# A change to a kernel

A Trainium2 kernel in Tile. Each change is traced through the code before it is run; then its result is given, and at the end why.

## The inputs

From the reference program:

~~~python
D_MODEL = 1024
BATCH = 1
SEQ = 256
DEPTH = 1
HEAD_DIM = 64
N_HEADS_FOX = 8
N_HEADS_MOBA = 8
FOX_WIDTH = N_HEADS_FOX * HEAD_DIM
MOBA_WIDTH = N_HEADS_MOBA * HEAD_DIM
MIX_WIDTH = FOX_WIDTH + MOBA_WIDTH
IN_WIDTH = 3 * FOX_WIDTH + 3 * MOBA_WIDTH + N_HEADS_FOX
Q_BLOCK = 128
MOBA_BLOCK = 256
MOBA_TOPK = 3
MOBA_Q_CHUNK = 64
NUM_BUCKETS = 32
MAX_DISTANCE = 128
N_EXPERTS = 32
TOP_K = 4
D_EXPERT = D_MODEL
SWIGLU_LIMIT = 7.0
SWIGLU_ALPHA = 1.702
EXPERT_ROW_BLOCK = 128
RMS_EPS = 1e-6
D_FF = 2816
F_GROUPS = 4
F_GROUP_CH = 128
F_WIDTH = F_GROUPS * F_GROUP_CH
DA_HEADS = 4
DA_HEAD_DIM = 64
DA_V_DIM = 2 * DA_HEAD_DIM
QK_WIDTH = DA_HEADS * 2 * DA_HEAD_DIM
V_WIDTH = DA_HEADS * DA_V_DIM
GATE_WIDTH = 2 * D_MODEL
IN_WIDTH_2 = F_WIDTH + 2 * QK_WIDTH + V_WIDTH + GATE_WIDTH
REL_BUCKETS = 32
REL_MAX_DIST = 128
NORM_EPS = 1e-6
SUBLN_EPS = 1e-5
_drawn_inputs = setup_inputs
def setup_inputs(seed=0):
    out = dict(first_inputs(seed))
    for name, value in second_inputs(seed + 1).items():
        if name != "x":
            out[name + "_2"] = value
    return out
def setup_inputs(seed=0):
    import zlib
    import numpy as np
    out = dict(_drawn_inputs(seed))
    spreads = {}
    factors = {'g_post_ffn': 3.39,
     'b_router': 2.841,
     'b_gate_up': 8.0,
     'b_down': 8.0,
     'ffn1_norm_2': 6.884,
     'mix_norm_2': 4.402,
     'lambda_q2_2': 37.52,
     'lambda_k2_2': 200.0,
     'subln_g_2': 179.325,
     'ffn2_norm_2': 29.562,
     'final_norm_2': 22.516,
     'rel_bias_2': 7.101,
     'lambda_k1_2': 4.118}
    for name, (base, spread) in spreads.items():
        noise = np.random.default_rng([zlib.crc32(name.encode()), seed]).standard_normal(out[name].shape)
        drawn = base * np.exp(spread * noise) if base else spread * noise
        out[name] = jnp.asarray(drawn.astype(out[name].dtype))
    for name, factor in factors.items():
        out[name] = (out[name] * factor).astype(out[name].dtype)
    return out
~~~

## The kernel

This version passes the check below. Parts that the changes do not touch are left out, as marked.

~~~python
import numpy as np
from contextlib import ExitStack
import concourse.bass as bass
import concourse.tile as tile
from concourse import mybir
import concourse._compat as _compat
def _quiet(msg, *args, **kwargs):
    pass
_compat.warn_once_per_call_stack = _quiet
_compat.log.warn_once_per_call_stack = _quiet
try:
    bass.log.warn_once_per_call_stack = _quiet
except Exception:
    pass
F32 = mybir.dt.float32
F32R = mybir.dt.float32r
BF = mybir.dt.bfloat16
I32 = mybir.dt.int32
U8 = mybir.dt.uint8
AF = mybir.ActivationFunctionType
OP = mybir.AluOpType
ET = mybir.EngineType
PSUM = bass.MemoryType.PSUM
AX = mybir.AxisListType
T, D, KD = 256, 1024, 8
NE, SL = 32, 64
FF, NFF = 2816, 22
RING = 6
NEG = -1.0e30
BIG = 1.0e6
_V = {}
# ... lines 32 to 38 left out
NVEC = _n
def _consts():
    p = np.arange(128)
    ident = np.eye(128)
    ones = np.ones((128, 128))
    iota = np.tile(np.arange(64), 2)[None, :] + np.zeros((128, 1))
# ... lines 45 to 74 left out
BID_THR = [1, 2, 3, 4, 5, 6, 7, 8, 12, 16, 23, 32, 46, 64, 91]
OVERFLOW_IFS = True
def build(tc, A, out, dbg=None):
# ... lines 78 to 81 left out
    keep = ctx.enter_context(tc.tile_pool(name="keep", bufs=1))
    rings = []
    def open_ring(n):
        cm = tc.tile_pool(name=f"ring{len(rings)}", bufs=n, reuse_waits="tile")
        rings.append({"cm": cm, "pool": cm.__enter__(), "cap": n, "live": []})
    def close_ring():
        rings.pop()["cm"].__exit__(None, None, None)
    open_ring(4)
    open_ring(RING - 4)
    dram = ctx.enter_context(tc.tile_pool(name="scratch", bufs=1, space=bass.MemoryType.DRAM))
    def dump(name, t):
        if name in dbg:
            nc.sync.dma_start(dbg[name], t)
    xT = keep.tile([128, KD, T], F32, name="xT")
    vecs = keep.tile([128, NVEC], F32, name="vecs")
    c1 = keep.tile([128, 416], F32, name="c1")
    nc.sync.dma_start(vecs, A["vecs"])
    nc.sync.dma_start(c1, A["c1"])
    ident, ones, iota, sel3 = c1[:, 0:128], c1[:, 128:256], c1[:, 256:384], c1[:, 384:416]
    def V(name, j=None):
        a, b = _V[name]
        return vecs[:, a:b] if j is None else vecs[:, a + j:a + j + 1]
    plan = []
    def add(key, src, cols=4096, parts=128):
        plan.append((key, src, cols, parts))
# ... lines 107 to 125 left out
    def plan_ffn(n):
        for c in range(11):
            add((n, "gu", c), A[n + "_gu"][c])
            if c % 2 == 0:
                k0 = 2 * c
                nk = min(4, NFF - k0)
                add((n, "dn", c // 2), A[n + "_wd"][128 * k0:128 * (k0 + nk), :].rearrange("(k p) f -> p k f", p=128),
                    1024 * nk)
# ... lines 134 to 144 left out
    tiles = {}
    state = {"issued": 0, "done": set()}
    first2 = index["ffn1", "gu", 0]
    def fill():
        while state["issued"] < len(plan):
# ... lines 150 to 163 left out
            t = rg["pool"].tile([128, 4096], F32, name="ring")
# ... lines 165 to 170 left out
    def chunk(key):
        return tiles[index[key]]
    def release(key):
        i = index[key]
        tiles.pop(i)
        state["done"].add(i)
        fill()
    def split(pool, src, shape, tag, bufs, pattern=None):
        hi = pool.tile(shape, F32R, name=tag + "h", bufs=bufs)
        lo = pool.tile(shape, F32R, name=tag + "l", bufs=bufs)
        nc.scalar.activation(hi, src, AF.Copy)
        nc.vector.tensor_tensor(lo, src, hi.bitcast(F32), op=OP.subtract)
        return hi, lo
    class Stream:
        def __init__(self, pool, pieces, bufs):
            self.pool, self.pieces, self.bufs = pool, pieces, bufs
            self.made, self.used, self.t = 0, 0, {}
        def _make(self, n):
            while self.made < min(n, len(self.pieces)):
# ... lines 190 to 193 left out
                hi = self.pool.tile([128, 512], F32R, name="wh", bufs=self.bufs)
                lo = self.pool.tile([128, 512], F32R, name="wl", bufs=self.bufs)
# ... lines 196 to 206 left out
        def get(self):
            self._make(self.used + 1)
            self.used += 1
            return self.t.pop(self.used - 1)
        def ahead(self, n=None):
            self._make(self.used + (n or self.bufs - 1))
    def cols(key, kk=KD, tiles_=4):
        out_ = []
        for j in range(tiles_):
            for h in range(kk // 4):
                out_.append((key, lambda c, j=j, h=h: c.rearrange("p (k n) -> p k n", k=kk)[
                    :, 4 * h:4 * h + 4, 128 * j:128 * j + 128], j == tiles_ - 1 and h == kk // 4 - 1))
        return out_
    def krows(key, nk, n=512):
        m = n // 512
        return [(key, lambda c, i=i: c[:, 512 * i:512 * i + 512], i == nk * m - 1) for i in range(nk * m)]
    def mm3(o, wh, wl, mh, ml, start, stop):
        nc.tensor.matmul(o, lhsT=wh, rhs=mh, start=start, stop=False, skip_group_check=True)
        nc.tensor.matmul(o, lhsT=wh, rhs=ml, start=False, stop=False, skip_group_check=True)
        nc.tensor.matmul(o, lhsT=wl, rhs=mh, start=False, stop=stop, skip_group_check=True)
    def rstd_of(pool, ps_sum, n, eps, newton, tags=("rsv", "rsr")):
        v = pool.tile([128, T], F32, name=tags[0], bufs=1)
        nc.vector.tensor_scalar(v, ps_sum, 1.0 / n, eps, op0=OP.mult, op1=OP.add)
        r = pool.tile([128, T], F32, name=tags[1], bufs=1)
        nc.scalar.activation(r, v, AF.Ln)
        nc.scalar.activation(r, r, AF.Exp, scale=-0.5)
        if newton:
            a = pool.tile([128, T], F32, name="sq", bufs=3)
            nc.vector.scalar_tensor_tensor(a, r, -0.5, v, op0=OP.mult, op1=OP.mult)
            nc.vector.tensor_mul(a, a, r)
            nc.vector.scalar_tensor_tensor(r, a, 1.5, r, op0=OP.add, op1=OP.mult)
        return r
    LNEXP = "natural_log_exp_and_others"
    nc.scalar.preload_act_table_set(LNEXP)
    fa = ExitStack()
    pa = fa.enter_context(tc.tile_pool(name="pa", bufs=1, side="right"))
    ps = fa.enter_context(tc.tile_pool(name="psa", bufs=2, space=PSUM))
    c2 = pa.tile([128, 1036], F32, name="c2")
    mask, tri, strict = c2[:, 0:256], c2[:, 256:768], c2[:, 768:896]
    sel16, ab, flip = c2[:, 896:904], c2[:, 904:908], c2[:, 908:1036]
    oh = pa.tile([32, 384], F32, name="st", bufs=2)
    rb = pa.tile([32, 8], F32, name="rb")
    wr = keep.tile([128, KD, NE], F32, name="wr")
    wf = pa.tile([128, KD, 128], F32, name="vb")
    nc.gpsimd.memset(wf, 0.0)
    nc.sync.dma_start(xT, A["xT"])
    def small():
        for i in range(2):
            nc.sync.dma_start(wf[:, :, 8 * i:8 * i + 8], A["win_f"])
        nc.sync.dma_start(c2, A["c2"][:, 0:1036])
        nc.sync.dma_start(oh, A["c2"][0:32, 1036:1420])
        nc.sync.dma_start(rb, A["rel_bias"])
        nc.sync.dma_start(wr, A["w_router"].rearrange("(k p) e -> p k e", p=128))
    state["small"] = small
    fill()
    cs32 = pa.tile([128, KD, 32], F32, name="cs32")
    nc.vector.memset(cs32, 0.0)
    sg = pa.tile([128, KD], F32, name="sg")
# ... lines 265 to 268 left out
    def sumsq_tile(pool, pst, src, k, n=KD, eng="act"):
        sq = pool.tile([128, T], F32, name="sq", bufs=3)
        nc.scalar.activation(sq, src, AF.Square)
        nc.tensor.matmul(pst, lhsT=ones, rhs=sq, start=(k == 0), stop=(k == n - 1), skip_group_check=True)
    pss = ps.tile([128, T], F32, name="mm")
# ... lines 274 to 276 left out
    xr = pa.tile([128, KD, T], F32, name="qkb")
    for k in range(KD):
        nc.vector.tensor_mul(xr[:, k], xT[:, k], rs)
    mod = keep.tile([128, 48], F32, name="mod")
    ada_row = {}
    def ada(j):
        ada_a(j)
        ada_b(j)
    def ada_a(j):
        w = chunk(("ada", j))
        p = ps.tile([128, 512], F32, name="mm")
        for r in range(2):
            for g in range(4):
                k = 4 * r + g
                nc.tensor.matmul(p[32 * g:32 * g + 32], lhsT=cs32[:, k], rhs=w[:, 512 * k:512 * k + 512],
                                 start=(r == 0), stop=(r == 1), skip_group_check=True)
        release(("ada", j))
        ada_row[j] = pa.tile([128, 512], F32, name="row", bufs=1)
        nc.vector.tensor_copy(ada_row[j], p)
    def ada_b(j):
        row = ada_row.pop(j)
        pm = ps.tile([128, 4], F32, name="mm")
        for i in range(4):
            nc.tensor.matmul(pm[:, i:i + 1], lhsT=row[:, 128 * i:128 * i + 128], rhs=ones[:, 0:1],
                             start=True, stop=True)
        b0 = _V["b_ada"][0] + 4 * j
        nc.vector.tensor_add(mod[:, 4 * j:4 * j + 4], pm, vecs[:, b0:b0 + 4])
    for j in range(4):
        ada(j)
    def gain(name, sc0, g):
        a = keep.tile([128, KD], F32, name=name)
        nc.vector.scalar_tensor_tensor(a, mod[:, sc0:sc0 + 8], 1.0, V(g), op0=OP.add, op1=OP.mult)
        return a
    gm = gain("gm", 8, "g_pre_mix")
    biasM = keep.tile([128, 8, T], F32, name="bias8")
    def moba_table():
        pb = ps.tile([8, 384], F32, name="mm")
        nc.tensor.matmul(pb, lhsT=rb, rhs=oh, start=True, stop=True)
        tb = pa.tile([8, 384], F32, name="row", bufs=1)
        nc.vector.tensor_copy(tb, pb)
        tbd = dram.tile([8, 384], F32, name="tbd")
        nc.gpsimd.dma_start(tbd, tb)
        tap = tbd[:, :]
        nc.gpsimd.dma_start(biasM, bass.AP(tensor=tap.tensor, offset=tap.offset, ap=[[1, 128], [384, 8], [1, T]]))
    def moba_flip(i):
        p = ps.tile([128, 2, T], F32, name="mm")
        nc.tensor.matmul(p, lhsT=flip, rhs=biasM[:, 2 * i:2 * i + 2], start=True, stop=True)
        nc.vector.tensor_tensor(biasM[:, 2 * i:2 * i + 2], p, mask[:, None, :].to_broadcast([128, 2, T]), op=OP.add)
    qk, qT, kT, vt = {}, {}, {}, {}
    def proj_out(n):
        qk[n] = pa.tile([128, 2, 4, T], F32, name="qk" + n)
        qT[n], kT[n] = qk[n][:, 0], qk[n][:, 1]
        vt[n] = pa.tile([128, 2, 512], F32, name="v" + n)
# ... lines 330 to 334 left out
        pq_ = cols(("win", g))
# ... lines 336 to 339 left out
    ws = Stream(pa, pieces, 4)
    def proj_tile(st, p, bh, bl, kk=KD):
        for h in range(kk // 4):
            wh, wl = st.get()
            for i in range(4):
                k = 4 * h + i
                s = slice(128 * i, 128 * i + 128)
                mm3(p, wh[:, s], wl[:, s], bh[:, k], bl[:, k], k == 0, k == kk - 1)
            st.ahead()
    def proj_tok(st, pool, bh, bl):
        p = [pool.tile([128, 512], F32, name="mm") for _ in range(2)]
        for k in range(KD):
            wh, wl = st.get()
            for tt in range(2):
                s = slice(128 * tt, 128 * tt + 128)
                mm3(p[tt], bh[:, k, s], bl[:, k, s], wh, wl, k == 0, k == KD - 1)
            st.ahead()
        return p
    bg = keep.tile([96, 3072], BF, name="bg")
    def expert_bias():
        b = chunk(("bexp",))
        for i in range(12):
            s = slice(256 * i, 256 * i + 256)
            nc.gpsimd.tensor_copy(bg[0:96, s], b[0:96, s])
            r = pa.tile([96, 256], F32, name="cumS", bufs=2)
            for g in (32, 64):
                nc.gpsimd.tensor_tensor(r[g:g + 32], b[g:g + 32, s], bg[g:g + 32, s], op=OP.subtract)
                nc.gpsimd.tensor_copy(bg[g:g + 32, s], r[g:g + 32])
                if g == 64:
                    nc.gpsimd.tensor_tensor(r[g:g + 32], r[g:g + 32], bg[g:g + 32, s], op=OP.subtract)
                    nc.gpsimd.tensor_copy(bg[g:g + 32, s], r[g:g + 32])
    def q_tile(n, j):
        p = ps.tile([128, T], F32, name="mm")
        proj_tile(ws, p, hh, hl)
        nc.scalar.activation(qT[n][:, j], p, AF.Copy, scale=0.125)
    def k_tile(n, j):
        p = ps.tile([128, T], F32, name="mm")
        proj_tile(ws, p, hh, hl)
        nc.vector.tensor_copy(kT[n][:, j], p)
    hh = pa.tile([128, KD, T], F32R, name="big_h")
    hl = pa.tile([128, KD, T], F32R, name="big_l")
    for k in range(KD):
        nc.scalar.activation(hh[:, k], xr[:, k], AF.Identity, bias=mod[:, k:k + 1], scale=gm[:, k:k + 1])
        t = pa.tile([128, T], F32, name="sq", bufs=3)
# ... lines 384 to 393 left out
    pf = ps.tile([128, T], F32, name="mm")
    proj_tile(ws, pf, hh, hl)
    z = pa.tile([16, T], F32, name="z")
    az = pa.tile([16, T], F32, name="sq", bufs=3)
    lfT = pa.tile([128, 2, 16], F32, name="lfT")
    cum = {}
    cumB = pa.tile([16, T], F32, name="cumB")
# ... lines 401 to 406 left out
    def forget_sums():
        p = ps.tile([128, 2, 16], F32, name="sc", bufs=2)
        for tt in range(2):
            nc.tensor.transpose(p[:, tt], z[:, 128 * tt:128 * tt + 128], ident[0:16, 0:16])
        nc.vector.tensor_copy(lfT, p)
        pc = ps.tile([16, T], F32, name="sc", bufs=2)
        for tt in range(2):
            nc.tensor.matmul(pc, lhsT=lfT[:, tt], rhs=tri[:, T * tt:T * tt + T], start=(tt == 0), stop=(tt == 1))
        cum["A"] = pa.tile([16, T], F32, name="z")
        nc.vector.tensor_scalar(cum["A"], pc, ab[0:16, 0:1], ab[0:16, 1:2], op0=OP.mult, op1=OP.add)
        nc.vector.tensor_scalar(cumB, pc, ab[0:16, 2:3], ab[0:16, 3:4], op0=OP.mult, op1=OP.add)
    for tt, p in enumerate(proj_tok(ws, ps, hh, hl)):
# ... lines 419 to 421 left out
    PT = {}
    def head(h):
        return ("a", h) if h < 8 else ("b", h - 8)
    def scores(h):
# ... lines 426 to 428 left out
        p = ps.tile([128, 384], F32, name="sc", bufs=2)
        fox = n == "a"
        if fox:
            cs = pa.tile([16, T], F32, name="cumS", bufs=2)
# ... lines 433 to 440 left out
        s = pa.tile([128, 384], F32, name="s", bufs=2)
        nm = pa.tile([128, 2], F32, name="nm", bufs=2)
        sm = pa.tile([128, 2], F32, name="sm", bufs=4)
# ... lines 444 to 452 left out
    def trans(h):
        s, _ = PT[h]
        pt = ps.tile([128, 384], F32, name="pt", bufs=1)
        for i in range(3):
            nc.tensor.transpose(pt[:, 128 * i:128 * i + 128], s[:, 128 * i:128 * i + 128], ident)
        st_[h] = pa.tile([128, 384], F32, name="st", bufs=2)
        if h % 2:
            nc.scalar.activation(st_[h], pt, AF.Copy)
        else:
            nc.vector.tensor_copy(st_[h], pt)
    def pv(h):
        n, hd = head(h)
        _, sm = PT.pop(h)
        st = st_.pop(h)
        if h % 2 == 0:
            pmix[h // 2] = (ps.tile([128, 2, 128], F32, name="mix", bufs=1),
                            pa.tile([128, 2, 128], F32, name="mix", bufs=4))
# ... lines 470 to 479 left out
    def mixT(j):
        _, mx = pmix.pop(j)
        pt = ps.tile([128, T], F32, name="vv", bufs=2)
        for i in range(2):
            nc.tensor.transpose(pt[:, 128 * i:128 * i + 128], mx[:, i], ident)
        nc.scalar.activation(mh[:, j], pt, AF.Copy)
        nc.vector.tensor_tensor(ml[:, j], pt, mh[:, j].bitcast(F32), op=OP.subtract)
# ... lines 487 to 489 left out
    for h in range(17):
        if h < 16:
            scores(h)
        if h == 8:
            mh = pa.tile([128, KD, T], F32R, name="big_h")
            ml = pa.tile([128, KD, T], F32R, name="big_l")
            expert_bias()
        if h < 8:
# ... lines 498 to 500 left out
            if h == 0:
                pvb = [ps.tile([128, 512], F32, name="vv", bufs=2) for _ in range(2)]
# ... lines 503 to 527 left out
    gtm = keep.tile([128, KD], F32, name="gtm")
    nc.vector.tensor_mul(gtm, mod[:, 16:24], V("g_post_mix"))
    gf = gain("gf", 32, "g_pre_ffn")
    gtf = keep.tile([128, KD], F32, name="gtf")
    nc.vector.tensor_mul(gtf, mod[:, 40:48], V("g_post_ffn"))
    ys = pa.tile([128, KD, T], F32, name="qka")
    pss = ps.tile([128, T], F32, name="sc", bufs=2)
    late = []
    for nt in range(KD):
        p = ps.tile([128, T], F32, name="mm")
        proj_tile(ws, p, mh, ml)
        sq = pa.tile([128, T], F32, name="sq", bufs=3)
# ... lines 540 to 544 left out
    nc.tensor.matmul(pss, lhsT=ones, rhs=late.pop(0), start=False, stop=True, skip_group_check=True)
    rs = rstd_of(pa, pss, D, 1e-6, True)
    pss = ps.tile([128, T], F32, name="sc", bufs=2)
# ... lines 548 to 553 left out
    h2 = pa.tile([128, KD, T], F32, name="qkb")
    for k in range(KD):
        t = pa.tile([128, T], F32, name="sq", bufs=3)
        nc.vector.tensor_mul(t, xT[:, k], rs)
        nc.scalar.activation(h2[:, k], t, AF.Identity, bias=mod[:, 24 + k:25 + k], scale=gf[:, k:k + 1])
    posm = keep.tile([128, 2, NE], F32, name="posm")
    gate = keep.tile([128, 2, NE], F32, name="gate")
    cnt = keep.tile([1, NE], I32, name="cnt")
    pl = ps.tile([128, 2, NE], F32, name="mm")
    for tt in range(2):
# ... lines 564 to 566 left out
    lg = pa.tile([128, 2, NE], F32, name="lg")
    nc.vector.tensor_tensor(lg, pl, V("b_router")[:, None, :].to_broadcast([128, 2, NE]), op=OP.add)
    m8 = pa.tile([128, 2, 8], F32, name="m8")
    lr = pa.tile([128, 2, NE], F32, name="lr")
    mk = pa.tile([128, 2, NE], F32, name="mk")
    nm2 = pa.tile([128, 2], F32, name="nm2")
    gs = pa.tile([128, 2], F32, name="gs")
    for tt in range(2):
# ... lines 575 to 579 left out
    pp = ps.tile([128, 2, NE], F32, name="mm")
# ... lines 581 to 583 left out
    pcnt = ps.tile([1, NE], F32, name="mm")
    for tt in range(2):
# ... lines 586 to 588 left out
    nc.vector.tensor_tensor(posm, posm, pp, op=OP.add)
    for tt in range(2):
# ... lines 591 to 594 left out
    for tt in range(2):
        nc.vector.tensor_scalar(gate[:, tt], gate[:, tt], gs[:, tt:tt + 1], None, op0=OP.mult)
    dump("gate", gate); dump("posm", posm)
    h2t = keep.tile([128, 2, D], F32, name="bias8")
    for tt in range(2):
        for c in range(2):
            p = ps.tile([128, 512], F32, name="mm")
# ... lines 602 to 609 left out
    keep2 = ctx.enter_context(tc.tile_pool(name="keep2", bufs=1, side="right"))
# ... lines 611 to 613 left out
    pe = fm.enter_context(tc.tile_pool(name="pe", bufs=1, side="right"))
    ps = fm.enter_context(tc.tile_pool(name="pse", bufs=1, space=PSUM))
    acc = ps.tile([128, KD, T], F32, name="acc", bufs=1)
    sel = pe.tile([128, NE], BF, name="sel")
# ... lines 618 to 620 left out
    def slots(e, r):
        z, nb = ("z", 1) if r else ("", 2)
        po = pe.tile([128, 2], F32, name="po" + z, bufs=nb)
        nc.vector.tensor_scalar(po, posm[:, :, e], float(-(32 + SL * r) if r else 0), None, op0=OP.add)
        S = pe.tile([128, 2, SL], F32, name="S" + z, bufs=nb)
        Sg = pe.tile([128, 2, 128], F32, name="Sg" + z, bufs=nb)
        for tt in range(2):
            nc.vector.tensor_scalar(S[:, tt], iota[:, 0:SL], po[:, tt:tt + 1], None, op0=OP.is_equal)
            nc.vector.tensor_scalar(Sg[:, tt], iota, po[:, tt:tt + 1], gate[:, tt, e:e + 1], op0=OP.is_equal,
                                    op1=OP.mult)
        return S, Sg
    def gather(e, r, pre=None):
        S, Sg = pre or slots(e, r)
        p = ps.tile([128, KD, SL], F32, name="rot", bufs=2)
        for k in range(KD):
            for tt in range(2):
                nc.tensor.matmul(p[:, k], lhsT=h2t[:, tt, 128 * k:128 * k + 128], rhs=S[:, tt], start=(tt == 0),
                                 stop=(tt == 1), skip_group_check=True)
        xe = pe.tile([128, KD, SL], F32, name="xe" + ("z" if r else ""), bufs=1 if r else 2)
        nc.scalar.activation(xe, p, AF.Copy)
        return xe, Sg
    def sgT(Sg, r=0):
        p = ps.tile([128, T], F32, name="rot", bufs=2)
        for tt in range(2):
            nc.tensor.transpose(p[:, 128 * tt:128 * tt + 128], Sg[:, tt], ident)
        s = pe.tile([128, T], F32, name="SgT" + ("z" if r else ""), bufs=1 if r else 2)
        nc.scalar.activation(s, p, AF.Copy)
        return s
    def gate_up(e, xe, r=0):
        pg = ps.tile([128, 512], F32, name="h", bufs=2)
        pl_ = ps.tile([128, 512], F32, name="h", bufs=2)
        lse = sel[0:96, e:e + 1].to_broadcast([96, SL])
        for j in range(4):
            w = chunk(("gu", e, j)).rearrange("p (k f) -> p k f", k=2)
            for i, p in enumerate((pg, pl_)):
                if j == 0:
                    for hf in range(2):
                        c = 1024 * i + 512 * hf
                        nc.tensor.matmul(p[64 * hf:64 * hf + 64], lhsT=lse, rhs=bg[0:96, c:c + 512], start=True,
                                         stop=False, skip_group_check=True)
                for kk in range(2):
                    k = 2 * j + kk
                    for hf in range(2):
                        c = 1024 * i + 512 * hf
                        nc.tensor.matmul(p[64 * hf:64 * hf + 64], lhsT=xe[:, k], rhs=w[:, kk, c:c + 512],
                                         start=False, stop=(k == KD - 1), skip_group_check=True)
        g = pe.tile([128, 512], F32, name="glu", bufs=1)
        nc.vector.tensor_scalar(g, pg, 7.0, None, op0=OP.min)
        s = pe.tile([128, 512], F32, name="sig", bufs=1)
        nc.scalar.activation(s, g, AF.Sigmoid, scale=1.702)
        l = pe.tile([128, 512], F32, name="yz" if r else "lin", bufs=1)
        nc.vector.tensor_scalar(l, pl_, 7.0, -7.0, op0=OP.min, op1=OP.max)
        nc.vector.scalar_tensor_tensor(l, l, 1.0, g, op0=OP.add, op1=OP.mult)
        nc.vector.tensor_mul(l, l, s)
        return l
    def actT(a, t=None):
        p = ps.tile([128, 4, 128], F32, name="rot", bufs=2)
        for j in range(4):
            nc.tensor.transpose(p[:, j], a[:, 128 * j:128 * j + 128], ident)
        if t is None:
            t = pe.tile([128, 4, 128], F32, name="aT", bufs=1)
        nc.scalar.activation(t, p, AF.Copy)
        return t
    def down(e, at, r=0):
        py = ps.tile([128, 512], F32, name="h", bufs=2)
        lse = sel[0:96, e:e + 1].to_broadcast([96, SL])
        for oh_ in range(2):
            c = 2048 + 512 * oh_
            nc.tensor.matmul(py[64 * oh_:64 * oh_ + 64], lhsT=lse, rhs=bg[0:96, c:c + 512], start=True, stop=False,
                             skip_group_check=True)
        for c in range(2):
            w = chunk(("dn", e, c)).rearrange("p (k f) -> p k f", k=4)
            for j in range(4):
                for oh_ in range(2):
                    nc.tensor.matmul(py[64 * oh_:64 * oh_ + 64], lhsT=at[:, j, 64 * c:64 * c + 64],
                                     rhs=w[:, j, 512 * oh_:512 * oh_ + 512], start=False, stop=(c == 1 and j == 3),
                                     skip_group_check=True)
        y = pe.tile([128, 512], F32, name="y" + ("z" if r else ""), bufs=1 if r else 2)
        nc.scalar.activation(y, py, AF.Copy)
        return y
    def combine(y, s):
        for dd in range(4):
            for oh_ in range(2):
                nc.tensor.matmul(acc[:, 4 * oh_ + dd], lhsT=y[64 * oh_:64 * oh_ + 64, 128 * dd:128 * dd + 128],
                                 rhs=s[64 * oh_:64 * oh_ + 64, :], start=False, stop=False, skip_group_check=True)
    def gate_up_q(e, at):
        po = pe.tile([128, 2], F32, name="poz", bufs=1)
        nc.vector.tensor_scalar(po, posm[:, :, e], -64.0, None, op0=OP.add)
        S = pe.tile([128, 2, SL], F32, name="Sz", bufs=1)[:, :, 0:32]
        for tt in range(2):
            nc.vector.tensor_scalar(S[:, tt], iota[:, 0:32], po[:, tt:tt + 1], None, op0=OP.is_equal)
        p = ps.tile([128, KD, 32], F32, name="rot", bufs=2)
        for k in range(KD):
            for tt in range(2):
                nc.tensor.matmul(p[:, k], lhsT=h2t[:, tt, 128 * k:128 * k + 128], rhs=S[:, tt], start=(tt == 0),
                                 stop=(tt == 1), skip_group_check=True)
        xe = pe.tile([128, KD, SL], F32, name="xez", bufs=1)[:, :, 0:32]
        nc.scalar.activation(xe, p, AF.Copy)
        p = ps.tile([128, 512], F32, name="h", bufs=2)
        lse = sel[0:96, e:e + 1].to_broadcast([96, 32])
        for k in range(-1, KD):
            w = chunk(("gu", e, max(k, 0) // 2)).rearrange("p (k f) -> p k f", k=2)
            for g in range(4):
                c = slice(512 * g, 512 * g + 512)
                if k < 0:
                    nc.tensor.matmul(p[32 * g:32 * g + 32], lhsT=lse, rhs=bg[0:96, c], start=True, stop=False,
                                     skip_group_check=True)
                else:
                    nc.tensor.matmul(p[32 * g:32 * g + 32], lhsT=xe[:, k], rhs=w[:, k % 2, c], start=False,
                                     stop=(k == KD - 1), skip_group_check=True)
        g = pe.tile([128, 512], F32, name="glu", bufs=1)[0:64]
        nc.vector.tensor_scalar(g, p[0:64], 7.0, None, op0=OP.min)
        s = pe.tile([128, 512], F32, name="sig", bufs=1)[0:64]
        nc.scalar.activation(s, g, AF.Sigmoid, scale=1.702)
        l = pe.tile([128, 512], F32, name="yz", bufs=1)[0:64]
        nc.vector.tensor_scalar(l, p[64:128], 7.0, -7.0, op0=OP.min, op1=OP.max)
        nc.vector.scalar_tensor_tensor(l, l, 1.0, g, op0=OP.add, op1=OP.mult)
        nc.vector.tensor_mul(l, l, s)
        p = ps.tile([128, 4, 64], F32, name="rot", bufs=2)
        for j in range(4):
            nc.tensor.transpose(p[:, j], l[:, 128 * j:128 * j + 128], ident[0:64, 0:64])
        nc.scalar.activation(at, p, AF.Copy)
    def down_q(e, at):
        po = pe.tile([128, 2], F32, name="poz", bufs=1)
        nc.vector.tensor_scalar(po, posm[:, :, e], -64.0, None, op0=OP.add)
        Sg = pe.tile([128, 2, 128], F32, name="Sgz", bufs=1)
        for tt in range(2):
            nc.vector.tensor_scalar(Sg[:, tt].rearrange("p (g s) -> p g s", g=4),
                                    iota[:, None, 0:32].to_broadcast([128, 4, 32]), po[:, tt:tt + 1],
                                    gate[:, tt, e:e + 1], op0=OP.is_equal, op1=OP.mult)
        p = ps.tile([128, 512], F32, name="h", bufs=2)
        lse = sel[0:96, e:e + 1].to_broadcast([96, 32])
        for o in range(2):
            nc.tensor.matmul(p[64 * o:64 * o + 32], lhsT=lse, rhs=bg[0:96, 2048 + 512 * o:2560 + 512 * o], start=True,
                             stop=False, skip_group_check=True)
        for j in range(4):
            for o in range(2):
                for c in range(2):
                    w = chunk(("dn", e, c)).rearrange("p (k f) -> p k f", k=4)
                    g = 64 * o + 32 * c
                    nc.tensor.matmul(p[g:g + 32], lhsT=at[:, j, 32 * c:32 * c + 32],
                                     rhs=w[:, j, 512 * o:512 * o + 512], start=(c == 1 and j == 0), stop=(j == 3),
                                     skip_group_check=True)
        y = pe.tile([128, 512], F32, name="yz", bufs=1)
        nc.scalar.activation(y, p, AF.Copy)
        return y, sgT(Sg, 1)
    bias2 = keep2.tile([128, 4, 2, T], F32, name="bias2")
    pk = pe.tile([128, T], I32, name="bk1")
    pq = pe.tile([128, 2], I32, name="pq")
    nc.gpsimd.dma_start(pk, bass.AP(tensor=A["pos"].tensor, offset=A["pos"].offset, ap=[[0, 128], [1, T]]))
    nc.gpsimd.dma_start(pq, A["pos"].rearrange("(a p) -> p a", p=128))
    bucket = pe.tile([128, 2, T], BF, name="bucket")
    bscr = {}
    def buckets():
        def hl(t, shape, nm):
            parts = []
            for i, (op, by) in enumerate(((OP.arith_shift_right, 12), (OP.bitwise_and, 4095))):
                ti = pe.tile(shape, I32, name="sq", bufs=3)
                nc.vector.tensor_scalar(ti, t, by, None, op0=op)
                if nm == "pk":
                    tf = pe.tile([128, 512], F32, name=("sig", "lin")[i], bufs=1)[:, 0:T]
                else:
                    tf = pe.tile(shape, F32, name=nm + str(i))
                nc.vector.tensor_copy(tf, ti)
                parts.append(tf)
            hi, lo = parts
            return hi, lo
        kh, kl = hl(pk, [128, T], "pk")
        qh, ql = hl(pq, [128, 2], "pq")
        rel = pe.tile([128, 2, T], F32, name="glu", bufs=1)
        for a in range(2):
            r1 = pe.tile([128, T], F32, name="sq", bufs=3)
            nc.vector.tensor_scalar(r1, kh, qh[:, a:a + 1], 4096.0, op0=OP.subtract, op1=OP.mult)
            nc.vector.tensor_scalar(rel[:, a], kl, ql[:, a:a + 1], None, op0=OP.subtract)
            nc.vector.tensor_add(rel[:, a], rel[:, a], r1)
        n = pe.tile([128, 2, T], F32, name="nrel")
        nc.vector.scalar_tensor_tensor(n, rel, -1.0, rel, op0=OP.mult, op1=OP.max)
        nc.vector.tensor_scalar(bucket, rel, 0.0, 16.0, op0=OP.is_gt, op1=OP.mult)
        bscr["n"] = n
    def bucket_step(i):
        for th in BID_THR[3 * i:3 * i + 3]:
            nc.vector.scalar_tensor_tensor(bucket, bscr["n"], float(th), bucket, op0=OP.is_ge, op1=OP.add)
    def bias_step(b):
        m = pe.tile([128, 2, T], U8, name="bm", bufs=1)
        nc.vector.tensor_scalar(m, bucket, float(b), None, op0=OP.is_equal)
        for h in range(4):
            t0 = _V["rel_bias_2"][0] + 4 * b + h
            val = vecs[:, t0:t0 + 1]
            if b == 0:
                nc.vector.tensor_copy(bias2[:, h], val[:, :, None].to_broadcast([128, 2, T]))
            else:
                nc.vector.copy_predicated(bias2[:, h], m, val[:, :, None].to_broadcast([128, 2, T]))
    steps = [buckets] + [lambda i=i: bucket_step(i) for i in range(5)] + [lambda b=b: bias_step(b) for b in range(32)]
    nxt = gather(0, 0)
    pend = None
    for e in range(NE):
        xe, Sg = nxt
        pre = slots(e + 1, 0) if e + 1 < NE else None
        a = gate_up(e, xe)
        v = nc.values_load(cnt[0:1, e:e + 1], engines=[ET.PE, ET.Activation, ET.DVE], min_val=0, max_val=T,
                           skip_runtime_bounds_check_because="a count of at most 256 tokens")
        more = [pe.tile([128, 4, 128], F32, name=f"aTz{r}") for r in range(1, 4)]
        aq = pe.tile([128, 4, 64], F32, name="aTq")
        with ExitStack() as st:
            st.enter_context(tc.If(v > SL))
            gate_up_q(e, aq)
            for r in range(1, 4):
                st.enter_context(tc.If(v > 32 + SL * r))
                xe2, _ = gather(e, r)
                actT(gate_up(e, xe2, r), more[r - 1])
        for j in range(4):
            release(("gu", e, j))
        if e + 1 < NE:
            nxt = gather(e + 1, 0, pre)
        s = sgT(Sg)
        at = actT(a)
        if pend:
            combine(*pend)
        y = down(e, at)
        pend = (y, s)
        with ExitStack() as st:
            st.enter_context(tc.If(v > SL))
            combine(*down_q(e, aq))
            for r in range(1, 4):
                st.enter_context(tc.If(v > 32 + SL * r))
                s2 = sgT(slots(e, r)[1], r)
                combine(down(e, more[r - 1], r), s2)
        for j in range(2):
            release(("dn", e, j))
        for _ in range(2):
            if steps:
                steps.pop(0)()
    combine(*pend)
    pss = ps.tile([128, T], F32, name="rot", bufs=2)
    nc.scalar.preload_act_table_set(LNEXP)
    for k in range(KD):
        sumsq_tile(pe, pss, acc[:, k], k)
    rs = rstd_of(pe, pss, D, 1e-6, False, ("sig", "lin"))
    for k in range(KD):
        t = pe.tile([128, T], F32, name="sq", bufs=3)
        nc.vector.scalar_tensor_tensor(t, acc[:, k], gtf[:, k:k + 1], rs, op0=OP.mult, op1=OP.mult)
        nc.vector.tensor_add(xT[:, k], xT[:, k], t)
    dump("x2", xT)
# ... lines 864 to 868 left out
    pb2 = fb.enter_context(tc.tile_pool(name="pb2", bufs=1, side="right"))
# ... lines 870 to 894 left out
    def norm_begin(ps_, g, need_ps):
        xh = pb2.tile([128, KD, T], F32R, name="big_h")
        xl = pb2.tile([128, KD, T], F32R, name="big_l")
        pss_ = ps_.tile([128, T], F32, name=need_ps, bufs=2)
# ... lines 899 to 903 left out
        for k in range(KD):
            sq = pb2.tile([128, T], F32, name="sq", bufs=3)
# ... lines 906 to 909 left out
    def ffn(n, g):
        fx = ExitStack()
        ps_ = fx.enter_context(tc.tile_pool(name="ps" + n, bufs=1, space=PSUM))
        pd = ps_.tile([128, KD, T], F32, name="pd", bufs=1)
        pf_ = fx.enter_context(tc.tile_pool(name="pf" + n, bufs=1, side="right"))
# ... lines 915 to 917 left out
        def gu(t):
            p = ps_.tile([128, 2, T], F32, name="gu", bufs=2)
            for i in range(2):
                proj_tile(ws, p[:, i], xh, xl)
            a = pf_.tile([128, 2, T], F32, name="a", bufs=2)
            nc.vector.tensor_tensor(a, p, r[:, None, :].to_broadcast([128, 2, T]), op=OP.mult)
            s = pf_.tile([128, T], F32, name="sl", bufs=2)
            nc.scalar.activation(s, a[:, 0], AF.Silu)
            nc.vector.tensor_mul(a[:, 0], s, a[:, 1])
            act[t] = split(pf_, a[:, 0], [128, T], "act", 3)
        def dn(t):
            ah, al = act.pop(t)
            for h in range(2):
                wh, wl = ws.get()
                for i in range(4):
                    j = 4 * h + i
                    c = slice(128 * i, 128 * i + 128)
                    mm3(pd[:, j], wh[:, c], wl[:, c], ah, al, t == 0 and j % 2 == 0, t == NFF - 1)
                ws.ahead()
# ... lines 937 to 945 left out
    def mixer():
        fx = ExitStack()
        ps_ = fx.enter_context(tc.tile_pool(name="psm", bufs=2, space=PSUM))
        pmx = fx.enter_context(tc.tile_pool(name="pmx", bufs=1, side="right"))
        nc.scalar.preload_act_table_set(LNEXP)
        xh, xl, r = norm_begin(ps_, "mix_norm_2", "mm")
        prt = ps_.tile([128, 2, 128], F32, name="mm")
        for tt in range(2):
            nc.tensor.transpose(prt[:, tt], r[:, 128 * tt:128 * tt + 128], ident)
        rt = pmx.tile([128, 2], F32, name="rt")
        nc.vector.tensor_copy(rt, prt[:, :, 0])
        lm = pmx.tile([128, 2], F32, name="lm")
        lscr = pmx.tile([128, 64], F32, name="lscr")
# ... lines 959 to 964 left out
        nlam = pmx.tile([128, 1], F32, name="nlam")
        nc.vector.tensor_scalar(nlam, lm[:, 0:1], lm[:, 1:2], 0.2, op0=OP.subtract, op1=OP.add)
        nc.vector.tensor_scalar(nlam, nlam, -1.0, None, op0=OP.mult)
        sub = pmx.tile([128, 1], F32, name="sub")
        nc.vector.tensor_scalar(sub, V("subln_g_2"), 1.0 - (0.8 - 0.6), None, op0=OP.mult)
        q2 = pmx.tile([128, 4, T], F32, name="q2")
        k2 = pmx.tile([128, 4, T], F32, name="k2")
        v2 = pmx.tile([128, 2, 512], F32, name="v2")
        u2 = pmx.tile([128, 2, 512], F32, name="u2")
        sig = pmx.tile([128, KD, 2, T], F32, name="sig")
        dft = pmx.tile([128, 1280], F32, name="dft")
        nc.gpsimd.dma_start(dft, A["dft"])
        def pt(evac):
            p = ps_.tile([128, T], F32, name="mm")
            proj_tile(ws, p, xh, xl)
            evac(p)
        def ptok(dst):
            for tt, p in enumerate(proj_tok(ws, ps_, xh, xl)):
                nc.scalar.activation(dst[:, tt], p, AF.Copy, scale=rt[:, tt:tt + 1])
# ... lines 984 to 989 left out
        def sc2(h, qt):
            pr = []
            sm = pmx.tile([128, 2], F32, name="sm2", bufs=3)
            nm = pmx.tile([128, 2], F32, name="nm2", bufs=3)
            pps = [ps_.tile([128, T], F32, name="sc", bufs=2) for _ in range(2)]
# ... lines 995 to 997 left out
            for m in range(2):
                s = pmx.tile([128, T], F32, name="s2", bufs=3)
# ... lines 1000 to 1008 left out
        oh = pmx.tile([128, 4, T], F32R, name="oh")
        ol = pmx.tile([128, 4, T], F32R, name="ol")
        def pv2(h):
            p = ps_.tile([128, 2, T], F32, name="at", bufs=1)
# ... lines 1013 to 1016 left out
            at = pmx.tile([128, 2, T], F32, name="atT", bufs=2)
            nc.scalar.activation(at, p, AF.Copy)
            po = ps_.tile([128, 2, T], F32, name="ot", bufs=1)
# ... lines 1020 to 1022 left out
            sq = pb2.tile([128, T], F32, name="sq", bufs=3)
            nc.scalar.activation(sq, po[:, 0], AF.Square)
            o = pmx.tile([128, T], F32, name="o", bufs=1)
# ... lines 1026 to 1031 left out
        yh = pmx.tile([128, 4, T], F32R, name="yh")
        yl = pmx.tile([128, 4, T], F32R, name="yl")
        def fourier(g):
            c = dft
            p = ps_.tile([128, 2, T], F32, name="at", bufs=1)
# ... lines 1037 to 1041 left out
            v = pmx.tile([128, 2, T], F32, name="atT", bufs=2)
            nc.vector.tensor_copy(v, p)
            po = ps_.tile([128, 2, T], F32, name="ot", bufs=1)
# ... lines 1045 to 1069 left out
        gh = pb2.tile([128, KD, T], F32R, name="big_h")
        gl = pb2.tile([128, KD, T], F32R, name="big_l")
        for nt in range(KD):
            p = ps_.tile([128, 2, T], F32, name="mm")
            proj_tile(ws, p[:, 0], yh, yl, 4)
            proj_tile(ws, p[:, 1], oh, ol, 4)
            m = pmx.tile([128, 2, T], F32, name="mg", bufs=1)
# ... lines 1077 to 1080 left out
        for nt in range(KD):
            p = ps_.tile([128, T], F32, name="mm")
# ... lines 1083 to 1090 left out
    psl = fb.enter_context(tc.tile_pool(name="psl", bufs=1, space=PSUM))
    pss = psl.tile([128, T], F32, name="mm")
# ... lines 1093 to 1102 left out
def _colchunks(w, n=512):
    K, N = w.shape
    return np.ascontiguousarray(w.reshape(K // 128, 128, N // n, n).transpose(2, 1, 0, 3)).reshape(
        N // n, 128, K // 128 * n)
def _perpart(v):
    return np.ascontiguousarray(v.reshape(-1, 128).T)
def _rows(v):
    return np.broadcast_to(v.reshape(1, -1), (128, v.size))
# ... lines 1111 to 1147 left out
def kernel(**inputs):
# ... lines 1149 to 1152 left out
    args = {n[3:]: nc.dram_tensor(n, v.shape, mybir.dt.from_np(v.dtype), kind="ExternalInput").ap()
            for n, v in arrays.items()}
    out = nc.dram_tensor("out_0", (KD, 128, T), F32, kind="ExternalOutput").ap()
# ... lines 1156 to 1161 left out
~~~

## The check

Each version is built for the chip and then run in the instruction-level simulator with its race detector on. The run must end, and the outputs must be finite and agree with the reference within bounds. A version can fail by a data race, a semaphore race, a deadlock, NaN or inf, wrong values, a read of memory that it has not written, or a refusal by the build. The simulator fills memory that was never written with NaN and refuses most reads of bytes that still belong to an earlier tile. Tile gives a tile its slot at its first write; tiles of one tag take their slots in the order in which the code first writes them, while other ready work may be reordered; a deadlock over slots is found when the kernel is built. The race detector takes semaphore waits and drains, with what follows from them, as order. Queue order serves between TensorE's matmuls and transposes, except in the row-tile case below; on another engine it does not order a compute instruction's write after an earlier compute instruction's read, whatever the distance. It also counts as data races, when nothing orders them, two engines on one PSUM bank and 32-partition quadrant, reads included; two matmuls from different row tiles of one tiling mode into one bank and quadrant; and two Pool instructions in which different Q7 cores both read or both write the same 16 partitions, the cores being counted from each operand's start partition. A wait on an engine's compute instruction covers its earlier compute instructions. Most reads of SBUF or PSUM bytes last written under another tensor's name are refused, padding included.

## Change 1, to the kernel above

~~~diff
--- before.py
+++ after.py
@@ -629,16 +629,17 @@
             nc.vector.tensor_scalar(Sg[:, tt], iota, po[:, tt:tt + 1], gate[:, tt, e:e + 1], op0=OP.is_equal,
                                     op1=OP.mult)
         return S, Sg
-    def gather(e, r, pre=None):
-        S, Sg = pre or slots(e, r)
-        p = ps.tile([128, KD, SL], F32, name="rot", bufs=2)
-        for k in range(KD):
-            for tt in range(2):
-                nc.tensor.matmul(p[:, k], lhsT=h2t[:, tt, 128 * k:128 * k + 128], rhs=S[:, tt], start=(tt == 0),
-                                 stop=(tt == 1), skip_group_check=True)
-        xe = pe.tile([128, KD, SL], F32, name="xe" + ("z" if r else ""), bufs=1 if r else 2)
-        nc.scalar.activation(xe, p, AF.Copy)
-        return xe, Sg
+    def gather(S):
+        p = ps.tile([128, 512], F32, name="rot", bufs=2)
+        for tt in range(2):
+            for h in range(2):
+                nc.tensor.matmul(p[64 * h:64 * h + 64], lhsT=S[:, tt], rhs=h2t[:, tt, 512 * h:512 * h + 512],
+                                 start=(tt == 0), stop=(tt == 1), skip_group_check=True)
+        x = pe.tile([128, 512], F32, name="glu", bufs=1)
+        nc.scalar.activation(x, p, AF.Copy)
+        return x
+    def gatherT(x, r=0):
+        return actT(x, pe.tile([128, 4, 128], F32, name="xe" + ("z" if r else ""), bufs=1 if r else 2))
     def sgT(Sg, r=0):
         p = ps.tile([128, T], F32, name="rot", bufs=2)
         for tt in range(2):
@@ -646,7 +647,7 @@
         s = pe.tile([128, T], F32, name="SgT" + ("z" if r else ""), bufs=1 if r else 2)
         nc.scalar.activation(s, p, AF.Copy)
         return s
-    def gate_up(e, xe, r=0):
+    def gate_up(e, xe, r=0, hook=None):
         pg = ps.tile([128, 512], F32, name="h", bufs=2)
         pl_ = ps.tile([128, 512], F32, name="h", bufs=2)
         lse = sel[0:96, e:e + 1].to_broadcast([96, SL])
@@ -662,8 +663,10 @@
                     k = 2 * j + kk
                     for hf in range(2):
                         c = 1024 * i + 512 * hf
-                        nc.tensor.matmul(p[64 * hf:64 * hf + 64], lhsT=xe[:, k], rhs=w[:, kk, c:c + 512],
+                        nc.tensor.matmul(p[64 * hf:64 * hf + 64], lhsT=xe[:, k % 4, 64 * (k // 4):64 * (k // 4) + 64], rhs=w[:, kk, c:c + 512],
                                          start=False, stop=(k == KD - 1), skip_group_check=True)
+            if hook and j == 2:
+                hook()
         g = pe.tile([128, 512], F32, name="glu", bufs=1)
         nc.vector.tensor_scalar(g, pg, 7.0, None, op0=OP.min)
         s = pe.tile([128, 512], F32, name="sig", bufs=1)
@@ -703,22 +706,31 @@
             for oh_ in range(2):
                 nc.tensor.matmul(acc[:, 4 * oh_ + dd], lhsT=y[64 * oh_:64 * oh_ + 64, 128 * dd:128 * dd + 128],
                                  rhs=s[64 * oh_:64 * oh_ + 64, :], start=False, stop=False, skip_group_check=True)
-    def gate_up_q(e, at):
+    def slots_q(e, n, shape, tag, g=None):
         po = pe.tile([128, 2], F32, name="poz", bufs=1)
         nc.vector.tensor_scalar(po, posm[:, :, e], -64.0, None, op0=OP.add)
-        S = pe.tile([128, 2, SL], F32, name="Sz", bufs=1)[:, :, 0:32]
+        S = pe.tile(shape, F32, name=tag, bufs=1)
         for tt in range(2):
-            nc.vector.tensor_scalar(S[:, tt], iota[:, 0:32], po[:, tt:tt + 1], None, op0=OP.is_equal)
-        p = ps.tile([128, KD, 32], F32, name="rot", bufs=2)
-        for k in range(KD):
-            for tt in range(2):
-                nc.tensor.matmul(p[:, k], lhsT=h2t[:, tt, 128 * k:128 * k + 128], rhs=S[:, tt], start=(tt == 0),
-                                 stop=(tt == 1), skip_group_check=True)
-        xe = pe.tile([128, KD, SL], F32, name="xez", bufs=1)[:, :, 0:32]
-        nc.scalar.activation(xe, p, AF.Copy)
-        p = ps.tile([128, 512], F32, name="h", bufs=2)
+            nc.vector.tensor_scalar(S[:, tt, 0:32 * n].rearrange("p (g s) -> p g s", g=n),
+                                    iota[:, None, 0:32].to_broadcast([128, n, 32]), po[:, tt:tt + 1],
+                                    None if g is None else gate[:, tt, e:e + 1], op0=OP.is_equal,
+                                    **({} if g is None else {"op1": OP.mult}))
+        return S
+    def gather_q(e, xe):
+        S = slots_q(e, 1, [128, 2, SL], "Sz")
+        p = ps.tile([128, 2, T], F32, name="rot", bufs=2)
+        for tt in range(2):
+            for g in range(4):
+                nc.tensor.matmul(p[32 * g:32 * g + 32, 0], lhsT=S[:, tt, 0:32], rhs=h2t[:, tt, T * g:T * g + T],
+                                 start=(tt == 0), stop=(tt == 1), skip_group_check=True)
+        x = pe.tile([128, T], F32, name="SgTz", bufs=1)
+        nc.scalar.activation(x, p[:, 0], AF.Copy)
+        for c in range(2):
+            nc.tensor.transpose(p[:, 1, 128 * c:128 * c + 128], x[:, 128 * c:128 * c + 128], ident)
+        nc.scalar.activation(xe, p[:, 1], AF.Copy)
+    def gate_up_q(e, xe, p, ks):
         lse = sel[0:96, e:e + 1].to_broadcast([96, 32])
-        for k in range(-1, KD):
+        for k in ks:
             w = chunk(("gu", e, max(k, 0) // 2)).rearrange("p (k f) -> p k f", k=2)
             for g in range(4):
                 c = slice(512 * g, 512 * g + 512)
@@ -726,28 +738,24 @@
                     nc.tensor.matmul(p[32 * g:32 * g + 32], lhsT=lse, rhs=bg[0:96, c], start=True, stop=False,
                                      skip_group_check=True)
                 else:
-                    nc.tensor.matmul(p[32 * g:32 * g + 32], lhsT=xe[:, k], rhs=w[:, k % 2, c], start=False,
+                    x = 128 * (k % 2) + 32 * (k // 2)
+                    nc.tensor.matmul(p[32 * g:32 * g + 32], lhsT=xe[:, x:x + 32], rhs=w[:, k % 2, c], start=False,
                                      stop=(k == KD - 1), skip_group_check=True)
+    def act_q(p, l):
         g = pe.tile([128, 512], F32, name="glu", bufs=1)[0:64]
         nc.vector.tensor_scalar(g, p[0:64], 7.0, None, op0=OP.min)
         s = pe.tile([128, 512], F32, name="sig", bufs=1)[0:64]
         nc.scalar.activation(s, g, AF.Sigmoid, scale=1.702)
-        l = pe.tile([128, 512], F32, name="yz", bufs=1)[0:64]
         nc.vector.tensor_scalar(l, p[64:128], 7.0, -7.0, op0=OP.min, op1=OP.max)
         nc.vector.scalar_tensor_tensor(l, l, 1.0, g, op0=OP.add, op1=OP.mult)
         nc.vector.tensor_mul(l, l, s)
+    def down_q(e, l):
         p = ps.tile([128, 4, 64], F32, name="rot", bufs=2)
         for j in range(4):
             nc.tensor.transpose(p[:, j], l[:, 128 * j:128 * j + 128], ident[0:64, 0:64])
+        at = pe.tile([128, 4, 64], F32, name="aTq")
         nc.scalar.activation(at, p, AF.Copy)
-    def down_q(e, at):
-        po = pe.tile([128, 2], F32, name="poz", bufs=1)
-        nc.vector.tensor_scalar(po, posm[:, :, e], -64.0, None, op0=OP.add)
-        Sg = pe.tile([128, 2, 128], F32, name="Sgz", bufs=1)
-        for tt in range(2):
-            nc.vector.tensor_scalar(Sg[:, tt].rearrange("p (g s) -> p g s", g=4),
-                                    iota[:, None, 0:32].to_broadcast([128, 4, 32]), po[:, tt:tt + 1],
-                                    gate[:, tt, e:e + 1], op0=OP.is_equal, op1=OP.mult)
+        st = sgT(slots_q(e, 4, [128, 2, 128], "Sgz", 1), 1)
         p = ps.tile([128, 512], F32, name="h", bufs=2)
         lse = sel[0:96, e:e + 1].to_broadcast([96, 32])
         for o in range(2):
@@ -763,9 +771,9 @@
                                      skip_group_check=True)
         y = pe.tile([128, 512], F32, name="yz", bufs=1)
         nc.scalar.activation(y, p, AF.Copy)
-        return y, sgT(Sg, 1)
+        return y, st
     bias2 = keep2.tile([128, 4, 2, T], F32, name="bias2")
-    pk = pe.tile([128, T], I32, name="bk1")
+    pk = pe.tile([128, 512], I32, name="aT", bufs=1)[:, 0:T]
     pq = pe.tile([128, 2], I32, name="pq")
     nc.gpsimd.dma_start(pk, bass.AP(tensor=A["pos"].tensor, offset=A["pos"].offset, ap=[[0, 128], [1, T]]))
     nc.gpsimd.dma_start(pq, A["pos"].rearrange("(a p) -> p a", p=128))
@@ -775,7 +783,7 @@
         def hl(t, shape, nm):
             parts = []
             for i, (op, by) in enumerate(((OP.arith_shift_right, 12), (OP.bitwise_and, 4095))):
-                ti = pe.tile(shape, I32, name="sq", bufs=3)
+                ti = pe.tile([128, 512], I32, name="y", bufs=2)[:, 0:shape[1]]
                 nc.vector.tensor_scalar(ti, t, by, None, op0=op)
                 if nm == "pk":
                     tf = pe.tile([128, 512], F32, name=("sig", "lin")[i], bufs=1)[:, 0:T]
@@ -789,7 +797,7 @@
         qh, ql = hl(pq, [128, 2], "pq")
         rel = pe.tile([128, 2, T], F32, name="glu", bufs=1)
         for a in range(2):
-            r1 = pe.tile([128, T], F32, name="sq", bufs=3)
+            r1 = pe.tile([128, 512], F32, name="y", bufs=2)[:, 0:T]
             nc.vector.tensor_scalar(r1, kh, qh[:, a:a + 1], 4096.0, op0=OP.subtract, op1=OP.mult)
             nc.vector.tensor_scalar(rel[:, a], kl, ql[:, a:a + 1], None, op0=OP.subtract)
             nc.vector.tensor_add(rel[:, a], rel[:, a], r1)
@@ -810,43 +818,55 @@
                 nc.vector.tensor_copy(bias2[:, h], val[:, :, None].to_broadcast([128, 2, T]))
             else:
                 nc.vector.copy_predicated(bias2[:, h], m, val[:, :, None].to_broadcast([128, 2, T]))
-    steps = [buckets] + [lambda i=i: bucket_step(i) for i in range(5)] + [lambda b=b: bias_step(b) for b in range(32)]
-    nxt = gather(0, 0)
+    steps = [lambda i=i: bucket_step(i) for i in range(5)] + [lambda b=b: bias_step(b) for b in range(32)]
+    S, Sg = slots(0, 0)
+    x = gather(S)
+    xe = gatherT(x)
+    buckets()
     pend = None
     for e in range(NE):
-        xe, Sg = nxt
-        pre = slots(e + 1, 0) if e + 1 < NE else None
-        a = gate_up(e, xe)
+        nxt = slots(e + 1, 0) if e + 1 < NE else None
         v = nc.values_load(cnt[0:1, e:e + 1], engines=[ET.PE, ET.Activation, ET.DVE], min_val=0, max_val=T,
                            skip_runtime_bounds_check_because="a count of at most 256 tokens")
         more = [pe.tile([128, 4, 128], F32, name=f"aTz{r}") for r in range(1, 4)]
-        aq = pe.tile([128, 4, 64], F32, name="aTq")
+        xq = pe.tile([128, T], F32, name="xq")
+        lq = pe.tile([64, 512], F32, name="lq")
+        pq_ = ps.tile([128, 512], F32, name="rot", bufs=2)
+        def hook():
+            with tc.If(v > SL):
+                gather_q(e, xq)
+                gate_up_q(e, xq, pq_, range(-1, 6))
+        a = gate_up(e, xe, 0, hook)
         with ExitStack() as st:
             st.enter_context(tc.If(v > SL))
-            gate_up_q(e, aq)
+            gate_up_q(e, xq, pq_, range(6, 8))
+            act_q(pq_, lq)
             for r in range(1, 4):
                 st.enter_context(tc.If(v > 32 + SL * r))
-                xe2, _ = gather(e, r)
-                actT(gate_up(e, xe2, r), more[r - 1])
+                actT(gate_up(e, gatherT(gather(slots(e, r)[0]), r), r), more[r - 1])
         for j in range(4):
             release(("gu", e, j))
-        if e + 1 < NE:
-            nxt = gather(e + 1, 0, pre)
+        if nxt:
+            x = gather(nxt[0])
         s = sgT(Sg)
         at = actT(a)
+        if nxt:
+            xe = gatherT(x)
         if pend:
             combine(*pend)
         y = down(e, at)
         pend = (y, s)
         with ExitStack() as st:
             st.enter_context(tc.If(v > SL))
-            combine(*down_q(e, aq))
+            combine(*down_q(e, lq))
             for r in range(1, 4):
                 st.enter_context(tc.If(v > 32 + SL * r))
                 s2 = sgT(slots(e, r)[1], r)
                 combine(down(e, more[r - 1], r), s2)
         for j in range(2):
             release(("dn", e, j))
+        if nxt:
+            Sg = nxt[1]
         for _ in range(2):
             if steps:
                 steps.pop(0)()
@@ -854,10 +874,12 @@
     pss = ps.tile([128, T], F32, name="rot", bufs=2)
     nc.scalar.preload_act_table_set(LNEXP)
     for k in range(KD):
-        sumsq_tile(pe, pss, acc[:, k], k)
+        sq = pe.tile([128, 512], F32, name="y", bufs=2)[:, 0:T]
+        nc.scalar.activation(sq, acc[:, k], AF.Square)
+        nc.tensor.matmul(pss, lhsT=ones, rhs=sq, start=(k == 0), stop=(k == KD - 1), skip_group_check=True)
     rs = rstd_of(pe, pss, D, 1e-6, False, ("sig", "lin"))
     for k in range(KD):
-        t = pe.tile([128, T], F32, name="sq", bufs=3)
+        t = pe.tile([128, 512], F32, name="y", bufs=2)[:, 0:T]
         nc.vector.scalar_tensor_tensor(t, acc[:, k], gtf[:, k:k + 1], rs, op0=OP.mult, op1=OP.mult)
         nc.vector.tensor_add(xT[:, k], xT[:, k], t)
     dump("x2", xT)
~~~

### Trace

1. Hunks in order.
 - `gather(S)`: output turned to [128 = 64h+slot, 512] in a "rot" bank, copied to tag "glu". `gatherT` transposes it through `actT` into tag "xe"/"xez".
 - `gate_up`: new lhsT slice, and a hook after `j == 2`.
 - `slots_q`, `gather_q`, `gate_up_q(ks)`, `act_q`, `down_q`: the old quarter path split up. Tags poz, Sz, Sgz, SgTz, rot, glu, sig, aTq, h, yz.
 - `pk` moves to tag "aT"; `ti`, `r1`, `sq` and `t` move to tag "y".
 - Main loop: `buckets()` before it, `xq`, `lq` and `pq_` added, `values_load` earlier, a third If per expert, `gatherT` placed after `actT(a)`.

2. `gather` layout. `lhsT=S[:, tt]` is [128,64], rhs is 512 columns, output is `p[64 * h:64 * h + 64]`. So p[64h+s, c] is feature 512h+c of slot s. `x` is copied whole: h=0 and 1 fill all 128 partitions, so nothing unwritten is read. In `actT`, transpose j puts x[:,128j:128j+128] into p[:, j], so xe[f, j, 64h+s] is feature 512h+128j+f, which is block k=4h+j. The reader takes `xe[:, k % 4, 64 * (k // 4):64 * (k // 4) + 64]`: k=0 gives j=0,h=0; k=5 gives j=1,h=1; k=7 gives j=3,h=1. The layouts agree.

3. Accumulation flags in `gather`. The order is tt=0 for h=0 and h=1 with start, then tt=1 for both. Could the start of h=1 clear h=0's bits in the same bank? The Trainium skill's PSUM page limits the clear to the written quadrants: h=0 writes quadrants 0-1, h=1 writes 2-3. Both partial sums keep their bits. All four contract over 128 rows, so no second row tile appears. One output is 512 fp32, exactly one bank.

4. `gather_q`. With n=1, `S[:, tt, 0:32]` viewed as [128,1,32] is compared with `iota[:, None, 0:32]`, scalar2 None, no op1. The matmul reads `S[:, tt, 0:32]`, exactly the written part. Output `p[32 * g:32 * g + 32, 0]` holds features 256g..256g+255; four distinct quadrants again keep separate bits. `x` (SgTz, [128,256]) is written on all 128 partitions. Transpose c gives xq[f, 128c+32g+s] = feature 256g+128c+f, block k=2g+c. Reader: `x = 128 * (k % 2) + 32 * (k // 2)`. k=0 gives 0, k=3 gives 160 (c=1,g=1), k=7 gives 224. Correct.

5. Does PE collide with ACT in that bank? The transposes write `p[:, 1]` while ACT reads `p[:, 0]`, the same bank and quadrants. Each transpose takes `x`, which is that ACT copy's output, so PE waits for the copy's completion. The final `nc.scalar.activation(xe, p[:, 1], AF.Copy)` follows both transposes by data dependence. No overlap remains.

6. Split accumulation in `pq_`. The hook runs ks = -1..5, reading chunks `max(k, 0) // 2` = 0,0,0,1,1,2,2; these are the chunks j=0..2 that the main loop has just consumed and not released. The second If runs k=6,7 on chunk 3, consumed by main j=3; `release(("gu", e, j))` comes after that If. The bias matmul with start=True opens each quadrant once and k=7 stops it. Between the two Ifs only `pg` and `pl_` are written, in tag "h", other banks. So the partial sums and their bits survive.

7. Can "rot" with two slots deadlock? In the hook the first write is `p` of `gather_q` (one slot), then `pq_` takes the other. The earlier rot tiles of `sgT`, `actT`, `gatherT` and `down_q` have all been evacuated by ACT copies that need no later rot tile. From the hook to `act_q` no other rot tile is first written in code order. In the second If, `pq_` holds one slot only until `act_q`'s two DVE reads; `gather_q`'s slot is already free for `gather(r)`. `gather(r)` evacuates to glu before `actT` allocates again. Thus no cycle. PSUM totals acc 4 + rot 2 + h 2 = 8 banks, unchanged. "h" is not requested in the hook, where both its slots are held open; `act_q` works on `pq_` and asks for none either.

8. "glu", one slot. Expert e: main `g` is last read by `scalar_tensor_tensor(l, l, 1.0, g...)`; then `act_q` g, last read by its own `scalar_tensor_tensor`; then in each r, `x` of `gather`, read by `gatherT`'s transposes, before `gate_up`'s g. Python evaluates `gatherT(gather(...))` before entering `gate_up`. After the Ifs, `x = gather(nxt[0])` takes glu and is read by `gatherT(x)` later in the same trip; `sgT` and `actT` between do not use glu, nor does the third If. The next g comes in trip e+1. Before the loop: x, gatherT, then `rel` in `buckets()`, read into `n` and `bucket` there. Every holder's last reader precedes the next holder's first write.

9. Variables over trips. e=0: `xe` from slots(0,0), `Sg` the same; `nxt` is slots(1). `sgT(Sg)` uses expert 0's gate, `xe` becomes expert 1's after `gate_up`, `Sg = nxt[1]` at the end. Middle, e=16: the same by induction; "S" and "Sg" have 2 slots and slots(17) takes the ones of expert 15, whose readers have been issued. e=31: `nxt` is None, all three guards skip. The hook captures `e`, `xq`, `pq_` and is called in the same trip.

10. `xq` and `lq`. `xq` is written in the hook's If and read there and in the second If under the same `v > SL`. `lq` [64,512] is wholly written by `act_q` and read by `down_q`'s transposes with `ident[0:64, 0:64]` under the same condition. Not taken: neither written nor read. `aTq` is now both written and read within one If. `v` is loaded before the hook, on PE, Activation and DVE, the three engines the hook uses.

11. `down_q`. `slots_q(e, 4, [128, 2, 128], "Sgz", 1)` repeats 32 slots in four groups with op1 mult by the gate; `sgT` reads all 128 columns, all written. SgTz: `gather_q`'s x has been consumed by the hook's transposes before. Its matmuls into "h" are unaltered.

12. Tag moves. `pk` under "aT" is read only inside `buckets()`, before the first `actT(a)`; `gatherT` passes its own t, so it does not touch "aT". `ti[:, 0:shape[1]]` gives 256 or 2 columns, matching `t`; each is consumed before its slot comes round. Tail: `sq` and `t` under "y" follow `combine(*pend)`, the last reader of y. `rstd_of` with newton False never asks for "sq".

13. `steps` now has 5+32 = 37 entries against 64 pops, and `buckets()` precedes `bucket_step(0)`, so `bscr["n"]` exists. Space: sq 3 KiB and bk1 1 KiB leave, xq 1 KiB and lq 2 KiB come; the pool shrinks by 1 KiB.

14. Operands: new matmul outputs start at partitions 0/32/64/96 in PSUM, transposes are fp32 SBUF to PSUM, copies are on ACT, and no Pool instruction is added. `act_q`'s two-SBUF-input ops all start at partition 0.

15. Weighing: no fault was found. The riskiest new access is `pq_` held open in "rot" across two Ifs; it closes because nothing else of that tag is first written between them and `act_q` frees it before `gather(slots(e, r)[0])`. What remains is how the builder tracks a PSUM tile across conditional blocks. The forecast is that the version should pass.

Verdict before the run: it passes the check (chance of passing: 84 in 100).

### Result

The version deadlocked.

~~~text
DeadlockException: Deadlock detected!
Tile rot_2449 (needed by I-2440, BassTileConditionalBlock from kernel.py::840) is waiting for a slot of tag 'rot' (without tag= or offset=, a tile's tag is its name) of pool 'pse' (bufs=2); only 1 of that tag's slots is held (by rot_2329), but this control-flow block can't start until as many are free as its body uses.
If the tiles on a line above must be live at the same time, raise bufs= for their tag or give some of them another tag.
  line 1178, in kernel: with tile.TileContext(nc) as tc:
~~~

## Trying a fix

The message says that block I-2440 cannot start: its first "rot" tile is rot_2449, and rot_2329 holds one of two slots. Counting tiles and instructions from the code, 2329 is `pq_`; the hook's If is 2360, the second If 2424 and `act_q` ends at 2439. So 2440 is the nested `tc.If(v > 32 + SL * r)` for r=1, and 2449 is the tile of `gather`. `pq_` is first written in the hook's If and used again in the second If, so it stays held until the whole second If ends, although `act_q` has already read it. The nested body uses both slots (`gather`, then two `actT`). Step 7 took the slot as free after `act_q`. The change's use of `pq_` in both Ifs set this off. `pq_` must be released before the nest starts, and PSUM's 8 banks leave no third slot. Closing the second If after `act_q` does it. `down_q` creates its PSUM tiles inside its If, so nothing outside is held there.

~~~diff
--- before.py
+++ after.py
@@ -842,4 +842,5 @@
             gate_up_q(e, xq, pq_, range(6, 8))
             act_q(pq_, lq)
+        with ExitStack() as st:
             for r in range(1, 4):
                 st.enter_context(tc.If(v > 32 + SL * r))
~~~

The second If ends after `act_q`, its body takes no further "rot" tile, and `pq_` is then released. The chain from `v > 96` starts as a separate block with both slots free; its condition implies `v > 64`, so values are unchanged. No space is added. The risks are one more conditional per expert and a later fault in tags such as "glu" or "yz", or a race, that the build never reached. Those holders end before their blocks, so passing is likely. Chance of passing: 77 in 100.

The patched version passed the check.

The run confirms that closing the second If after `act_q` removes the deadlock, and that no later fault fails the check; the patched version was not run on a chip. The patch cures the fault for the check and keeps the whole change. "One more conditional per expert" is false: the number of `tc.If` calls is unchanged. What it gives up is that `v > 96` is now tested even when `v > 64` fails. "Nothing outside is held there" is false of `acc`, which has its own tag and four banks.

## Why change 1 failed

Rule, from the message: a control-flow block whose body uses none of the tiles that hold the tag's slots "can't start until as many are free as its body uses". Tile schedules an If as one discrete unit, so the need is met at entry or not at all, and a nested If has an entry of its own.

What protected these lines before the change was where the bank was used: `gate_up_q` took it under tag `h` inside the If and finished with it there. No `rot` or `h` tile passed from one If block into the next. `aq` and the tiles of `more`, written in the first If and read in the next, are SBUF tiles of other tags.

On a chip. The build stops while the instructions are being ordered, so no program exists and nothing reaches a chip.

The trace in hindsight. Step 7 went wrong. It asked the right question, then counted slots tile by tile: "In the second If, `pq_` holds one slot only until `act_q`'s two DVE reads; `gather_q`'s slot is already free". That treats the last read inside a block as the release of a tile first written outside it.

Step 15 repeats the error, closing its riskiest access with "`act_q` frees it before `gather(slots(e, r)[0])`". It also named "how the builder tracks a PSUM tile across conditional blocks" as the remaining doubt, yet did not count slots at the entry of the Ifs. The patched version makes the order that step 15 assumed real, by ending the block between the two.

To carry over. When a change carries a tile from one Tile If block into another, count the slots of its tag at the entry of each If nested in the second block: where the nested body does not use the carried tile, that tile's slot plus the slots that the nested body uses must fit `bufs`.
